# A change to a kernel

A Trainium2 kernel in raw Bass. Each change is traced through the code before it is run; then its result is given, and at the end why.

## The inputs

From the reference program:

~~~python
D_MODEL = 1024
BATCH = 1
SEQ = 128
DEPTH = 2
DEC_BATCH = 1
DEC_SEQ = 1024
PAST_LEN = 128
GRID_W = 64
N_MIXERS = 3
N_SC = len(range(0, DEPTH, N_MIXERS))
N_MLA = len(range(1, DEPTH, N_MIXERS))
N_HY = len(range(2, DEPTH, N_MIXERS))
D_FF = 4 * D_MODEL
MOD_CHUNKS = 6
EPS = 1e-6
N_HEADS = 16
QK_NOPE = 64
ROPE_DIM = 32
AXIS_ROPE = ROPE_DIM // 2
QK_DIM = QK_NOPE + ROPE_DIM
V_DIM = 64
Q_RANK = 384
KV_RANK = 256
ROPE_THETA = 10000.0
Q_BLOCK = 128
HY_EMB = 33
HY_BANDS = (HY_EMB - 1) // 2
HY_ORDER = 64
HY_TARGET = 1e-2
HY_FAST = 0.3
HY_SLOW = 1.5
kernel_name = 'hybrid_conv_mla_hyena_diffusion_step'
F32 = jnp.float32
~~~

The reference program's inputs, by name, type and shape:

~~~text
x_prompt: float32 [1, 128, 1024]
x_sample: float32 [1, 1024, 1024]
cache_ckv: float32 [1, 1, 128, 256]
cache_kpe: float32 [1, 1, 128, 32]
c: float32 [1, 1024]
c_ctx: float32 [1024]
norm1_g: float32 [2, 1024]
norm2_g: float32 [2, 1024]
mod_w: float32 [2, 1024, 6144]
mod_b: float32 [2, 6144]
mlp_w1: float32 [2, 1024, 4096]
mlp_w2: float32 [2, 4096, 1024]
sc_w_in: float32 [1, 1024, 3072]
sc_conv_w: float32 [1, 3, 1024]
sc_conv_b: float32 [1, 1024]
sc_w_out: float32 [1, 1024, 1024]
mla_w_dq: float32 [1, 1024, 384]
mla_q_norm_g: float32 [1, 384]
mla_w_uq: float32 [1, 384, 1536]
mla_w_dkv: float32 [1, 1024, 288]
mla_kv_norm_g: float32 [1, 256]
mla_w_ukv: float32 [1, 256, 2048]
mla_qn_g: float32 [1, 96]
mla_kn_g: float32 [1, 96]
mla_w_o: float32 [1, 1024, 1024]
hy_w_in: float32 [0, 1024, 3072]
hy_conv_w: float32 [0, 3, 3072]
hy_conv_b: float32 [0, 3072]
hy_f_w0: float32 [0, 33, 64]
hy_f_b0: float32 [0, 64]
hy_f_w1: float32 [0, 64, 64]
hy_f_b1: float32 [0, 64]
hy_f_w2: float32 [0, 64, 64]
hy_f_b2: float32 [0, 64]
hy_f_w3: float32 [0, 64, 2048]
hy_sin_freq: float32 [0, 64]
hy_bias: float32 [0, 1024]
hy_w_out: float32 [0, 1024, 1024]
~~~

## The kernel

This version passes the check below. Parts that the changes do not touch are left out, as marked.

~~~python
from contextlib import ExitStack
import concourse.bass as bass
from concourse import mybir
from concourse.alu_op_type import AluOpType as ALU
ACT = mybir.ActivationFunctionType
AX_X = mybir.AxisListType.X
F32 = mybir.dt.float32
F32R = mybir.dt.float32r
ds = bass.ds
P = 128
D = 1024
KT = D // P
NS, NP = 1024, 128
N = NS + NP
NT = N // P
TB = 384
BANK = 512
FF = 4 * D
HT = 4
CHUNKS = FF // (HT * P)
MODS = 6 * KT
FIRST_MODS = 2 * KT
MOD_SLOTS = 8
EPS = 1e-6
HEADS, NOPE, ROPE, QK, VD = 16, 64, 32, 96, 64
QR, KVR = 384, 256
QT, CT = QR // P, KVR // P
# ... lines 28 to 34 left out
WSLOT = 1024
LAYERS = 2
# ... lines 37 to 46 left out
MLP_BLOCKS = CHUNKS * BLOCKS_CHUNK
# ... lines 48 to 50 left out
B_LAT = B_MLP0 + MLP_BLOCKS
B_ATT = B_LAT + QT + CT + 1
# ... lines 53 to 72 left out
def block_stages(b):
    if B_ATT <= b < B_WO:
        return 0
    for start in (B_MLP0, B_MLP1):
        if start <= b < start + MLP_BLOCKS:
            return 1 if (b - start) % BLOCKS_CHUNK < HT else 2
    return 1
NORM_STAGES = {B_IN: 1, B_MLP0: 1, B_LAT: 1, B_ATT: 2, B_MLP1: 1}
# ... lines 81 to 85 left out
def attention_released(b):
    p, odd = divmod(b - B_ATT, 2)
# ... lines 88 to 90 left out
class Place:
    def __init__(self, **at):
        self.at, self.step, self.i = dict(at), {}, None
    def enter(self, i, **step):
        self.i, self.step, self.entered = i, step, dict(self.at)
    def leave(self, turns):
        for k, n in self.step.items():
            assert self.at[k] - self.entered[k] == n, (k, self.at[k] - self.entered[k], n)
            self.at[k] = self.entered[k] + n * turns
        for k in self.at:
            assert k in self.step or self.at[k] == self.entered[k], k
        self.i, self.step = None, {}
    def count(self, key, back=0, f=lambda n: n):
        n = self.at[key] - back
        v = f(n)
        if self.i is None or not self.step.get(key):
            return v
        return self.i * (f(n + self.step[key]) - v) + v
def build(nc, T, outs):
    y_prompt, y_sample, new_ckv, new_kpe = outs
    with ExitStack() as ctx:
        def sem(name):
            return ctx.enter_context(nc.semaphore(name))
# ... lines 114 to 124 left out
        ones = new("ones", [P, P])
        trig = new("trig", [P, 2, NT, ROPE])
        eps = new("eps", [P, 1])
# ... lines 128 to 130 left out
        cond = new("cond", [P, KT, 2])
        cond_tmp = new("cond_tmp", [P, KT, 2])
        gain = new("gain", [P, 4, KT, 2])
        rstd = new("rstd", [P, N])
# ... lines 135 to 142 left out
        w_raw = [new(f"w_raw{s}", [P, WSLOT]) for s in range(2)]
        w_hi = [new(f"w_hi{s}", [P, WSLOT], F32R) for s in range(2)]
        w_lo = [new(f"w_lo{s}", [P, WSLOT], F32R) for s in range(2)]
        G0 = cursor[0]
        v32 = new("v32", [P, KT, N])
        hid_hi = at("hid_hi", [P, HT, N], F32R, G0)
        hid_lo = at("hid_lo", [P, HT, N], F32R, G0 + HT * N * 4)
        mod_first = at("mod_first", [P, MOD_SLOTS, WSLOT], F32, G0)
# ... lines 151 to 159 left out
        x_in = at("x_in", [P, NT, D], F32, H0)
        vec_in = at("vec_in", [P, 2, P], F32, H0 + NT * D * 4)
        y_out = at("y_out", [P, NT, D], F32, H0)
# ... lines 163 to 168 left out
        mod_raw = [new(f"mod_raw{s}", [P, WSLOT]) for s in range(2)]
        TW = N + 4
        tmp = [new(f"tmp{s}", [P, TW]) for s in range(4)]
# ... lines 172 to 183 left out
        for s in range(PR):
            p32.append(new(f"p32_{s}", [P, BANK]))
            p_lo.append(at(f"p_lo{s}", [P, BANK], F32R, cursor[0] - BANK * 4))
            p_hi.append(new(f"p_hi{s}", [P, BANK], F32R))
        sums = new("sums", [P, N])
# ... lines 189 to 193 left out
        ps = nc.alloc_psum_tensor("ps", [P, 8 * BANK], F32)
        def bank(k, n=BANK):
            return ps[:, k * BANK:k * BANK + n]
        def stage_ps(s):
            return ps[:, 3 * (s % 2) * BANK:3 * (s % 2 + 1) * BANK].rearrange("p (t n) -> p t n", t=3)[:, :, 0:TB]
        def parts(s, tile):
            v = stage_ps(s)
# ... lines 201 to 206 stand in the diff
            return k % 3 * BANK
        def pv_ps(g, rows_, n):
            return ps[rows_, (5 + g % 3) * BANK:(5 + g % 3) * BANK + n]
        SEGS = ((0, NS, 0), (NS, N, 1))
        w_loaded = [sem(f"w_loaded{s}") for s in range(2)]
        m_loaded = [sem(f"m_loaded{s}") for s in range(2)]
        mf_loaded = [sem(f"mf_loaded{s}") for s in range(MOD_SLOTS)]
        x_loaded = [sem(f"x_loaded{s}") for s in range(3)]
        w_hi_done = sem("w_hi_done")
# ... lines 216 to 221 stand in the diff
        gains_in = sem("gains_in")
        vec_loaded = sem("vec_loaded")
        turn_mm = sem("turn_mm")
        turn_out = sem("turn_out")
        cond_act = sem("cond_act")
        cond_ready = sem("cond_ready")
# ... lines 228 to 233 left out
        h_lo_done = sem("h_lo_done")
# ... lines 235 to 271 left out
        def _(sp):
            L = Place(b=0, m=FIRST_MODS)
            def load(*pieces):
                s = L.at["b"] % 2
                for piece in pieces:
                    sp.lower_ap_dma(piece[3])
                if L.i is not None or L.at["b"] >= 2:
                    sp.wait_ge(w_lo_done, L.count("b", 1))
                for off, kt, n, src in pieces:
                    dst = w_raw[s][:, off:off + kt * n].rearrange("p (k n) -> p k n", k=kt)
                    sp.dma_start(dst, src).then_inc(w_loaded[s], 16)
                L.at["b"] += 1
            def load_mod(l, col):
                s = L.at["m"] % 2
# ... lines 286 to 292 stand in the diff
            for name, src in (("norm1_g", T["norm1_g"].rearrange("l (m p) -> (l m) p", p=P)),
                              ("norm2_g", T["norm2_g"].rearrange("l (m p) -> (l m) p", p=P)),
                              ("conv_w", T["sc_conv_w"].rearrange("l w (m p) -> (l w m) p", p=P)),
                              ("conv_b", T["sc_conv_b"].rearrange("l (m p) -> (l m) p", p=P)),
# ... lines 297 to 301 left out
                sp.dma_start(vec_in[a:z, 1, :], src).then_inc(vec_loaded, 16)
            sp.dma_start(ident[:, :], T["ident"]).then_inc(const_in, 16)
            xs = T["x_sample"][0].rearrange("(t p) n -> p t n", p=P)
            for g in range(2):
                sp.dma_start(x_in[:, 4 * g:4 * g + 4, :], xs[:, 4 * g:4 * g + 4, :]).then_inc(x_loaded[g], 16)
            sp.dma_start(x_in[:, NS // P, :], T["x_prompt"][0]).then_inc(x_loaded[2], 16)
            for m in range(FIRST_MODS):
                if m >= MOD_SLOTS:
                    sp.wait_ge(mod_mm, m - MOD_SLOTS + 1)
                sp.dma_start(mod_first[:, m % MOD_SLOTS, :].rearrange("p (k n) -> p k n", k=KT),
                             mod_v[0][:, :, m * P:(m + 1) * P]).then_inc(mf_loaded[m % MOD_SLOTS], 16)
            sp.dma_start(trig[:, :, :, :], T["trig"]).then_inc(gains_in, 16)
            sp.dma_start(kpe[:, CACHE_K, :], T["cache_kpe"][0, 0]).then_inc(gains_in, 16)
            sp.dma_start(g_q[:, :], T["mla_qn_g"].to_broadcast([P, QK])).then_inc(gains_in, 16)
            sp.dma_start(g_k[:, :], T["mla_kn_g"].to_broadcast([P, QK])).then_inc(gains_in, 16)
            def load_in(f, m):
                for k, part in enumerate((1, 2, 0)):
                    load((0, KT, P, win_v[:, :, ds(f * P + part * D, P)]))
                    load_mod(0, m * P + k * P)
            load_in(0, FIRST_MODS)
            load_in(1, FIRST_MODS + 3)
            with sp.Fori(1, KT // 2) as i:
                L.enter(i - 1, b=6, m=6)
                for f in range(2):
                    load_in(i * 2 + f, i * 6 + (FIRST_MODS + 3 * f))
                L.leave(KT // 2 - 1)
            with sp.Fori(0, KT // 2) as i:
                L.enter(i, b=2, m=2)
# ... lines 330 to 332 left out
                L.leave(KT // 2)
            def load_mlp(l, mods):
                with sp.Fori(0, CHUNKS) as c:
                    L.enter(c, b=2 * HT, m=6 if mods else 0)
                    for k in range(2 * HT):
                        if k < HT:
                            load((0, KT, P, w1_v[l][:, :, ds(c * HT * P + k * P, P)]))
                        else:
                            load((0, HT, 2 * P, w2_v[l][:, ds(c * HT, HT), (k - HT) * 2 * P:(k - HT + 1) * 2 * P]))
                        if mods and k < 6:
                            load_mod(1, c * 6 * P + k * P)
                    L.leave(CHUNKS)
            load_mlp(0, True)
            if LAYERS > 1:
                for col in (0, P):
                    load((0, KT, P, dq_v[:, :, col:col + P]))
                sp.wait_ge(stage_done, stages_through(B_LAT - 1))
                sp.dma_start(cache_in[:, :], T["cache_ckv"][0, 0]).then_inc(cache_loaded, 16)
# ... lines 351 to 353 left out
                with sp.Fori(0, PAIRS) as p:
                    L.enter(p, b=2)
# ... lines 356 to 359 left out
                    L.leave(PAIRS)
                load(*[(a * P, z - a, P, wo_v[:, a:z, 0:P]) for a, z in ((0, 3), (3, 6), (6, KT))])
                load((0, KT, P, wo_v[:, :, P:2 * P]))
                sp.wait_ge(sums_used, 3 + 3 * PAIRS)
                sp.dma_start(x[:, :, :], x_dram).then_inc(x_back, 16)
                with sp.Fori(1, KT // 2) as i:
                    L.enter(i - 1, b=2)
                    for j in range(2):
                        load((0, KT, P, wo_v[:, :, ds(i * 2 * P + j * P, P)]))
                    L.leave(KT // 2 - 1)
                load_mlp(1, False)
            for t in range(NT):
                sp.wait_ge(turn_out, TURNS - 2 * NT + 2 * t + 2)
                dst = y_prompt[0] if t == NT - 1 else y_sample[0, t * P:(t + 1) * P, :]
                sp.dma_start(dst, y_out[:, t, :]).then_inc(y_stored, 16)
# ... lines 375 to 384 stand in the diff
                pool.tensor_tensor(w_lo[s][:, 0:words], w_raw[s][:, 0:words], w_hi[s][:, 0:words].bitcast(F32),
                                   ALU.subtract).then_inc(w_lo_done, 1)
                L.at["b"] += 1
            def split_pairs(n):
                with pool.Fori(0, n) as i:
                    L.enter(i, b=2)
                    split_lo()
                    split_lo()
                    L.leave(n)
            def p_low(head, j):
                n = NP if j == STEPS - 1 else BANK
                s = (head * STEPS + j) % PR
                pool.wait_ge(p_hi_done, A.count("j", -1))
# ... lines 398 to 404 stand in the diff
                done = {}
                for part, value, signal in ((v_hi[:, :, VD:2 * VD], 1.0, p_free), (v_lo[:, :, VD:2 * VD], 0.0, p_free),
                                            (qT_lo[0][QK:QROWS, :], 0.0, p_free),
                                            (qT_lo[1][QK:QROWS, :], 0.0, arena_ready),
# ... lines 409 to 414 left out
                split_lo(block_words(B_ATT))
                split_lo(block_words(B_ATT + 1))
                split_lo(block_words(B_ATT))
                with pool.Fori(0, PAIRS - 1) as p:
                    L.enter(p, b=2)
                    A.enter(p, j=2 * STEPS)
                    for head in range(2):
                        for j in range(STEPS):
                            p_low(head, j)
                            if j == SPLIT_AT:
                                split_lo(block_words(B_ATT + 1) if head == 0 else WSLOT)
                    A.leave(PAIRS - 1)
                    L.leave(PAIRS - 1)
# ... lines 428 to 430 left out
                split_lo()
                split_pairs((B_END - B_WO - 2) // 2)
        @block.scalar
        def _(act):
            L = Place(b=0, s=2, hid=0)
            C = dict(sq=0, acc=0, t=0, h=0)
            A = Place(j=0, u=0, r=0, p=0)
            def split_hi(words=WSLOT):
# ... lines 439 to 441 left out
                if B_ATT <= b - 2 < B_WO:
                    act.wait_ge(unit_done, L.count("b", 2, attention_released))
                elif L.i is not None or b >= 2:
# ... lines 445 to 447 left out
            def rms(src, n, width):
                for j in range(n):
                    before = C["acc"] + (max(j - 2, 1) if j >= 2 else 0)
                    if before:
                        act.wait_ge(acc_done, before)
                    act.activation(tmp[j % 2][:, 0:N], src(j), ACT.Square, scale=width ** -0.5).then_inc(sq_done, 1)
                C["acc"] += n - 1
                act.wait_ge(stage_done, L.at["s"] - 1)
                act.activation(cols3(rstd[:, :]), stage_ps(L.at["s"]), ACT.Sqrt, bias=eps[:, 0:1]).then_inc(stage_free, 1)
                L.at["s"] += 1
            def norm(layer, which):
                act.wait_ge(stage_free, L.at["s"])
                rms(lambda j: x[:, j, :], KT, D)
                shift = layer * MODS + 3 * which * KT
                for j in range(KT):
                    act.wait_ge(t_done, C["t"] + 1)
                    for a, z, c in SEGS:
                        ins = act.activation(h_hi[:, j, a:z], tmp[j % 2][:, a:z], ACT.Identity,
                                             bias=mod[:, shift + j, c:c + 1])
                    ins.then_inc(h_hi_done, 1)
                    C["t"] += 1
# ... lines 469 to 471 left out
            def out_blocks(apart=False):
# ... lines 473 to 479 left out
                with act.Fori(0, n) as i:
                    L.enter(i, b=2, s=2)
                    two()
                    L.leave(n)
            def chunk(last=False):
                for k in range(2 * HT):
                    if not (last and k == 2 * HT - 1):
                        split_hi()
                    if k < HT:
                        act.wait_ge(stage_done, L.count("s", 1))
                        act.activation(cols3(tmp[0][:, 0:N]), stage_ps(L.at["s"]), ACT.Relu).then_inc(relu_done, 1)
                        L.at["s"] += 1
                        act.wait_ge(stage_free, L.count("s"))
                        act.activation(hid_hi[:, k, :], tmp[1][:, 0:N], ACT.Copy).then_inc(hid_hi_done, 1)
# ... lines 494 to 496 left out
            def mlp(last=False):
                n = CHUNKS - 1 if last else CHUNKS
                with act.Fori(0, n) as c:
                    L.enter(c, b=2 * HT, s=3 * HT, hid=HT)
                    chunk()
                    L.leave(n)
                if last:
                    chunk(True)
            act.wait_ge(turn_out, 2)
            for k, name in enumerate(("c", "c_ctx")):
                a, z = VEC[name]
                ins = act.activation(cond_tmp[:, :, k], vec[:, a:z], ACT.Exp, scale=-1.0)
            ins.then_inc(cond_act, 1)
            act.wait_ge(turn_out, 2 + 2 * NT)
            split_hi()
            norm(0, 0)
            def in_blocks():
                for k in range(6):
                    split_hi()
                    if k % 3 == 0:
                        act.wait_ge(stage_done, L.count("s", 1))
                        act.wait_ge(stage_free, L.count("s"))
                        act.activation(cols3(tmp[0][:, 0:N]), stage_ps(L.at["s"]), ACT.Copy).then_inc(stage_free, 1)
                    L.at["s"] += 1
            with act.Fori(0, KT // 2) as i:
                L.enter(i, b=6, s=6)
                in_blocks()
                L.leave(KT // 2)
            act.wait_ge(stage_free, L.at["s"])
            split_rows(v32)
            out_blocks()
            norm(0, 1)
            mlp(last=LAYERS == 1)
            if LAYERS > 1:
                norm(1, 0)
                for k in range(QT + CT + 1):
                    split_hi(block_words(L.at["b"]))
                    L.at["s"] += 1
                    if k == 0:
                        act.wait_ge(h_lo_done, 4 * KT)
                        act.dma_start(x_dram, x[:, :, :]).then_inc(x_spilled, 16)
                act.wait_ge(stage_free, L.at["s"])
                rms(lambda j: ql[:, j, :], QT, QR)
# ... lines 540 to 543 left out
                rms(lambda j: ckv[:, j, 0:N], CT, KVR)
# ... lines 545 to 555 left out
                def v_units(k):
                    for a, z in groups(KTILES, 4):
                        b0 = unit_ps(k)
                        unit_high(v_cols(v_hi, a, z), ps[:, b0:b0 + (z - a) * 2 * VD].rearrange(
                            "p (t h n) -> p t h n", h=2, n=VD))
                        k += 1
                def turn_units(k, s):
                    for dst, tiles in ((qT_hi[s], NT), (kT_hi[s], KTILES)):
                        for a, z in groups(tiles, 4):
                            b0 = unit_ps(k)
                            unit_high(dst[0:QK, a * P:z * P], ps[0:QK, b0:b0 + (z - a) * P])
                            k += 1
                def token_rstd():
                    act.wait_ge(ssq_done, A.count("r", -1))
                    act.activation(r_tok[:, :], ssq[:, :], ACT.Sqrt, bias=eps[:, 0:1]).then_inc(r_root, 1)
                    A.at["r"] += 1
                def step(head, j):
                    n = NP if j == STEPS - 1 else BANK
# ... lines 574 to 581 left out
                def output(head, qb, p):
                    n = NP if qb == 2 else BANK
                    g = head * 3 + qb
                    to, of = (slice(h * VD, h * VD + VD) for h in (head, 1 - head))
                    cols = slice(qb * BANK, qb * BANK + n)
# ... lines 587 to 591 left out
                    act.activation(sums[to, cols], pv_ps(g, of, n), ACT.Copy).then_inc(o_free, 1)
                def pair(last, p):
                    for pos in range(2 * STEPS):
# ... lines 595 to 609 left out
                        if j == SPLIT_AT and not last:
                            split_hi(block_words(B_ATT + 1) if head == 0 else WSLOT)
# ... lines 612 to 618 left out
                split_hi(block_words(B_ATT + 1))
# ... lines 620 to 622 left out
                split_hi(block_words(B_ATT))
                A.at["u"] += U_MAX
                with act.Fori(0, PAIRS - 1) as p:
                    L.enter(p, b=2)
                    A.enter(p, j=2 * STEPS, u=U_PAIR, r=1, p=1)
                    pair(False, p)
                    A.leave(PAIRS - 1)
                    L.leave(PAIRS - 1)
# ... lines 631 to 634 left out
                norm(1, 1)
                mlp(last=True)
        @block.tensor
        def _(pe):
            L = Place(b=0, s=2, m=0, hid=0)
            C = dict(turn=0, acc=0, h=0)
            def three(outs, k, first, last, lhs, rhs):
                ins = None
                for n, (a, b) in enumerate(((0, 0), (0, 1), (1, 0))):
# ... lines 644 to 646 left out
            def stage(w0, tiles, src, ready=None):
                s, slot = L.at["s"], L.at["b"] % 2
                pe.wait_ge(stage_free, L.count("s", 1))
# ... lines 650 to 662 left out
                weights()
                stage(lambda k: k * P, KT, (h_hi, h_lo), ready)
                L.at["b"] += 1
            def h_ready(base):
                return lambda k: pe.wait_ge(h_lo_done, base + k + 1)
# ... lines 668 to 683 stand in the diff
                    pe.wait_ge(turn_out, out_free)
                for k, (src, rows_) in enumerate(pieces):
                    ins = pe.transpose(ps[:, b * BANK + k * P:b * BANK + k * P + rows_], src, ident[0:rows_, 0:rows_])
                ins.then_inc(turn_mm, 1)
                C["turn"] += 1
            def sum_squares(n):
# ... lines 690 to 696 stand in the diff
                L.at["s"] += 1
            def mlp(mods):
                hb = C["h"]
                with pe.Fori(0, CHUNKS) as c:
                    L.enter(c, b=2 * HT, s=3 * HT, m=6 if mods else 0, hid=HT)
                    for k in range(2 * HT):
                        if k < HT:
                            h_block(h_ready(hb) if k == 0 else None)
                        else:
                            weights()
                            for half in range(2):
                                def hid_ready(t):
                                    pe.wait_ge(hid_lo_done, L.count("hid", -t - 1))
                                stage(lambda t: t * 2 * P + half * P, HT, (hid_hi, hid_lo),
                                      hid_ready if k == HT and half == 0 else None)
                            L.at["b"] += 1
                        if mods and k < 6:
                            mod_next()
                    L.at["hid"] += HT
                    L.leave(CHUNKS)
            pe.wait_ge(vec_loaded, 16 * 9)
            pe.wait_ge(const_in, 16)
            turn([(vec_in[0:2 * MODS, 0, :], 2 * MODS)], 0)
            turn([(vec_in[0:VROWS, 1, :], VROWS)], 0)
            for t in range(NT):
                pe.wait_ge(x_loaded[t // 4], 16)
                for g in range(2):
# ... lines 724 to 733 stand in the diff
                    h_block(h_ready(0) if k == 0 else None)
                    mod_next()
                L.leave(KT // 2)
            C["h"] = KT
            def out_blocks(mods):
                with pe.Fori(0, KT // 2) as i:
                    L.enter(i, b=2, s=2, m=2 if mods else 0)
                    for k in range(2):
                        h_block(h_ready(C["h"]) if k == 0 else None)
                        if mods:
                            mod_next()
                    L.leave(KT // 2)
                C["h"] += KT
            out_blocks(True)
            sum_squares(KT)
            mlp(True)
            C["h"] += KT
            if LAYERS > 1:
                sum_squares(KT)
# ... lines 753 to 755 left out
                pe.wait_ge(mod_done, 2 * MODS)
                pe.wait_ge(cache_loaded, 16)
                turn([(cache_in[:, k * P:(k + 1) * P], P) for k in range(CT)], C["turn"] - 1)
                pe.wait_ge(stage_free, L.at["s"])
                for a, z in groups(NT, 4):
                    turn([(kpe_t[:, t * P:(t + 1) * P], P) for t in range(a, z)], C["turn"] - 1)
                sum_squares(QT)
                sum_squares(CT)
                pe.wait_ge(t_done, 3 * KT + QT + CT)
                turn([(ckv[:, k, NS:N], P) for k in range(CT)], C["turn"] - 1)
                A = Place(j=0, u=0, g=0, m=0, tok=0)
                C["h"] += QT + CT
                pe.wait_ge(h_lo_done, C["h"])
                pe.wait_ge(stage_free, L.at["s"])
                pe.wait_ge(arena_ready, 2)
                def unit(k):
                    back = 0 if k == 0 else 2
                    if A.i is not None or A.at["u"] > back:
# ... lines 774 to 778 left out
                def qk_units(k):
                    weights()
                    for a, z in groups(NT, 2):
                        b0 = unit(k)
                        for t in range(a, z):
                            out = ps[:, b0 + (t - a) * 2 * QK:b0 + (t - a + 1) * 2 * QK]
# ... lines 785 to 792 left out
                def kv_units(k, slot, w0):
                    for a, z in groups(KTILES, 4):
                        b0 = unit(k)
                        for t in range(a, z):
                            out = ps[:, b0 + (t - a) * 2 * VD:b0 + (t - a + 1) * 2 * VD].rearrange(
# ... lines 798 to 807 left out
                def turn_units(k, head):
                    pe.wait_ge(tok_ready, A.count("tok"))
                    for src, tiles in ((q_tok, NT), (k_tok, KTILES)):
                        for a, z in groups(tiles, 4):
                            b0 = unit(k)
                            for t in range(a, z):
                                ins = pe.transpose(ps[0:QK, b0 + (t - a) * P:b0 + (t - a + 1) * P],
# ... lines 815 to 817 left out
                def max_tile(s, t):
                    if t == 0:
                        pe.wait_ge(unit_free, A.count("u"))
                    if A.i is not None or A.at["m"] > 0:
                        pe.wait_ge(max_free, A.count("m"))
                    keys = [(PROMPT_K * P, P, 0)] if t == NT - 1 else [
                        (0, BANK, 0), (BANK, BANK, BANK), (CACHE_K * P, P, 2 * BANK)]
                    for c0, n, b0 in keys:
                        ins = pe.matmul(ps[:, b0:b0 + n], qT_hi[s][0:QK, t * P:(t + 1) * P],
# ... lines 827 to 829 left out
                def max_unit(k):
                    pe.wait_ge(max_free, A.count("m"))
                    b0 = unit(k)
                    unit_end(pe.transpose(ps[0:NT, b0:b0 + P], row_max[:, :], ident[:, :]))
# ... lines 834 to 897 left out
                with pe.Fori(0, PAIRS - 1) as p:
                    L.enter(p, b=2)
                    A.enter(p, j=2 * STEPS, u=U_PAIR, g=6, m=2 * NT, tok=1)
                    pair(False)
                    A.leave(PAIRS - 1)
                    L.leave(PAIRS - 1)
                pair(True)
                out_blocks(False)
                sum_squares(KT)
                mlp(False)
            pe.wait_ge(stage_free, L.at["s"])
# ... lines 909 to 913 left out
        def _(dve):
            L = Place(b=0, s=2, m=0, hid=0)
            S = Place(n=0)
            C = dict(turn=0, sq=0, t=0, h=0, acc=0)
            def own(ins):
# ... lines 919 to 924 stand in the diff
                dve.tensor_scalar(mod[:, ds(index, 1), :].rearrange("p a c -> p (a c)"), bank(b, 2),
                                  mod_bias[:, ds(index, 1)], None, ALU.add).then_inc(mod_done, 1)
                L.at["m"] += 1
            def turn_out_(outs):
                b = 6 + C["turn"] % 2
                dve.wait_ge(turn_mm, C["turn"] + 1)
                ins = outs(b * BANK)
                ins.then_inc(turn_out, 1)
                C["turn"] += 1
            def add_squares(n):
                for j in range(1, n):
                    dve.wait_ge(sq_done, C["sq"] + j + 1)
                    a = tmp[0] if j == 1 else tmp[2]
                    dve.tensor_tensor(tmp[2][:, 0:N], a[:, 0:N], tmp[j % 2][:, 0:N], ALU.add).then_inc(acc_done, 1)
                    C["acc"] += 1
                    dve.wait_ge(acc_done, C["acc"])
                C["sq"] += n
            def root():
# ... lines 943 to 949 stand in the diff
                g0 = VEC["norm1_g" if which == 0 else "norm2_g"][0] + layer * KT
# ... lines 951 to 958 stand in the diff
                        dve.wait_ge(h_lo_done, C["h"])
                    for a, z, c in SEGS:
                        ins = dve.scalar_tensor_tensor(tmp[j % 2][:, a:z], x[:, j, a:z], gain[:, n, j, c:c + 1],
                                                       rstd[:, a:z], ALU.mult, ALU.mult)
                    ins.then_inc(t_done, 1)
                    C["t"] += 1
                scaled(0)
                for j in range(KT):
                    if j + 1 < KT:
                        scaled(j + 1)
                    C["h"] += 1
                    dve.wait_ge(t_done, C["t"] - (1 if j + 1 < KT else 0))
                    dve.wait_ge(h_hi_done, C["h"])
                    for a, z, c in SEGS:
                        ins = dve.scalar_tensor_tensor(h_lo[:, j, a:z], tmp[j % 2][:, a:z],
                                                       mod[:, shift + j, c:c + 1], h_hi[:, j, a:z].bitcast(F32),
                                                       ALU.add, ALU.subtract)
                    ins.then_inc(h_lo_done, 1)
            def low_rows(dst, src, hi, n):
                for j in range(n):
                    C["h"] += 1
                    dve.wait_ge(h_hi_done, C["h"])
                    dve.tensor_tensor(dst[:, j, :], src[:, j, :], hi[:, j, :].bitcast(F32),
                                      ALU.subtract).then_inc(h_lo_done, 1)
            def residual(j, gate):
                dve.wait_ge(stage_done, L.count("s", 1))
                dve.wait_ge(stage_free, L.count("s"))
                tile = x[:, ds(j, 1), :].rearrange("p a n -> p (a n)")
                for v, xt, c in parts(L.at["s"], tile):
                    ins = dve.scalar_tensor_tensor(xt, v, mod[:, ds(gate, 1), c:c + 1].rearrange("p a c -> p (a c)"), xt,
                                                   ALU.mult, ALU.add)
                ins.then_inc(stage_free, 1)
                L.at["s"] += 1
            def out_blocks(layer, mods):
# ... lines 993 to 1007 stand in the diff
                            if k == 0:
                                dve.wait_ge(stage_free, L.count("s"))
                            else:
                                dve.wait_ge(hid_lo_done, L.count("hid"))
                            dve.scalar_tensor_tensor(cols3(tmp[1][:, 0:N]), stage_ps(L.at["s"]), 0.0,
                                                     cols3(tmp[0][:, 0:N]), ALU.max, ALU.mult).then_inc(stage_free, 1)
                            L.at["s"] += 1
                            dve.wait_ge(stage_free, L.count("s"))
                            dve.wait_ge(hid_hi_done, L.count("hid", -1))
                            dve.tensor_tensor(hid_lo[:, k, :], tmp[1][:, 0:N], hid_hi[:, k, :].bitcast(F32),
                                              ALU.subtract).then_inc(hid_lo_done, 1)
                            L.at["hid"] += 1
                        else:
                            for half in range(2):
                                j = (k - HT) * 2 + half
                                residual(j, gate + j)
                        if mods and k < 6:
                            mod_out(c * 6 + (MODS + k))
                    L.leave(CHUNKS)
            turn_out_(lambda b: dve.tensor_copy(mod_bias[:, :], ps[:, b:b + 2 * MODS]))
            turn_out_(lambda b: dve.tensor_copy(vec[:, :], ps[:, b:b + VROWS]))
            dve.wait_ge(cond_act, 1)
            own(dve.tensor_scalar(cond_tmp[:, :, :], cond_tmp[:, :, :], 1.0, None, ALU.add))
            own(dve.reciprocal(cond_tmp[:, :, :], cond_tmp[:, :, :]))
            for k, name in enumerate(("c", "c_ctx")):
                a, z = VEC[name]
                ins = dve.tensor_tensor(cond[:, :, k], cond_tmp[:, :, k], vec[:, a:z], ALU.mult)
            ins.then_inc(cond_ready, 1)
            for t in range(NT):
# ... lines 1037 to 1045 stand in the diff
                ins = dve.memset(pad[:, c:c + 1], 0.0)
            own(ins)
            taps, bias0 = VEC["conv_w"][0], VEC["conv_b"][0]
            W2 = N + 2
            with dve.Fori(0, KT // 2) as i:
# ... lines 1051 to 1058 stand in the diff
                           pad[:, 1 + 2 * TB:1 + NS], pad[:, NS + 3:N + 3]]
                    for o, (v, g, _) in zip(dst, parts(L.at["s"], tmp[0])):
                        ins = dve.tensor_tensor(o, v, g, ALU.mult)
# ... lines 1062 to 1067 stand in the diff
                                          vec[:, ds(i * 2 + (bias0 + f), 1)], ALU.mult, ALU.add))
                    for w in (1, 2):
                        own(dve.scalar_tensor_tensor(tmp[2][:, 0:W2], pad[:, w:w + W2], col[w], tmp[2][:, 0:W2],
                                                     ALU.mult, ALU.add))
                    dve.wait_ge(stage_done, L.count("s", 1))
                    out = v32[:, ds(i * 2 + f, 1), :].rearrange("p a n -> p (a n)")
                    cv = [tmp[2][:, 0:2 * TB].rearrange("p (t n) -> p t n", t=2), tmp[2][:, 2 * TB:NS],
                          tmp[2][:, NS + 2:W2]]
                    for c, (v, o, _) in zip(cv, parts(L.at["s"], out)):
                        ins = dve.tensor_tensor(o, v, c, ALU.mult)
                    ins.then_inc(stage_free, 1)
                    L.at["s"] += 1
                    mod_out(i * 6 + (FIRST_MODS + 3 * f + 2))
                S.leave(KT // 2)
                L.leave(KT // 2)
            low_rows(h_lo, v32, h_hi, KT)
            out_blocks(0, True)
            norm(0, 1)
            mlp(0, True)
            if LAYERS > 1:
                norm(1, 0)
                for dst in [ql[:, j, :] for j in range(QT)] + [ckv[:, j, 0:N] for j in range(CT)] + [kpe_t[:, :]]:
                    dve.wait_ge(stage_done, L.at["s"] - 1)
                    dve.tensor_copy(cols3(dst), stage_ps(L.at["s"])).then_inc(stage_free, 1)
                    L.at["s"] += 1
                turn_out_(lambda b: dve.tensor_copy(ckv[:, :, N:KEYS], ps[:, b:b + CT * P].rearrange(
                    "p (k n) -> p k n", k=CT)))
                for a, z in groups(NT, 4):
                    turn_out_(lambda b: dve.tensor_copy(kpe[:, a:z, :], ps[:, b:b + (z - a) * P].rearrange(
                        "p (k n) -> p k n", k=z - a)[:, :, P - ROPE:P]))
                def latent_norm(t, n, cols, g0, hi, lo):
                    add_squares(n)
                    root()
                    for j in range(n):
                        dve.scalar_tensor_tensor(t[:, j, 0:N], t[:, j, 0:N], vec[:, g0 + j:g0 + j + 1], rstd[:, :],
                                                 ALU.mult, ALU.mult).then_inc(t_done, 1)
# ... lines 1104 to 1108 left out
                turn_out_(lambda b: dve.tensor_copy(ckv_out[:, :], ps[:, b:b + KVR]))
# ... lines 1110 to 1113 left out
                def gains(g, tiles):
                    return g[:, NOPE:QK].unsqueeze(1).to_broadcast([P, tiles, ROPE])
                dve.tensor_tensor(rot_cos[:, :, :], trig[:, 0, :, :], gains(g_q, NT), ALU.mult)
                for s in range(2):
                    ins = dve.tensor_tensor(halves(rot_sin[:, :, :])[:, :, :, s, :], halves(trig[:, 1, :, :])[:, :, :, s, :],
                                            halves(gains(g_q, NT))[:, :, :, 1 - s, :], ALU.mult)
                dve.tensor_tensor(g_qk[:, :], g_q[:, 0:NOPE], g_k[:, 0:NOPE], ALU.mult)
                own(dve.tensor_tensor(kpe_rot[:, :, :], kpe[:, :, :], gains(g_k, KTILES), ALU.mult))
                dve.tensor_tensor(rot_a[:, :, :], kpe_rot[:, 0:NT, :], trig[:, 0, :, :], ALU.mult)
                for s in range(2):
                    ins = dve.tensor_tensor(halves(rot_b[:, :, :])[:, :, :, s, :],
                                            halves(kpe_rot[:, 0:NT, :])[:, :, :, 1 - s, :],
                                            halves(trig[:, 1, :, :])[:, :, :, s, :], ALU.mult)
                own(ins)
                own(dve.tensor_tensor(kpe_rot[:, 0:NT, :], rot_a[:, :, :], rot_b[:, :, :], ALU.add))
                dve.wait_ge(arena_ready, 2)
                for t in range(KTILES):
                    ins = dve.tensor_tensor_reduce(junk[:, :, :].rearrange("p a n -> p (a n)")[:, t * ROPE:(t + 1) * ROPE],
                                                   kpe[:, t, :], kpe[:, t, :], 1.0 / QK, 0.0, ALU.mult,
                                                   ALU.add, kpe_sq[:, t:t + 1])
                own(ins)
                dve.wait_ge(new_stored, 32)
                A = Place(j=0, u=0, g=0, m=0, r=0)
# ... lines 1137 to 1144 left out
                def v_units(k):
                    for a, z in groups(KTILES, 4):
                        b0 = unit_ps(k)
                        unit_low(v_cols(v_lo, a, z), ps[:, b0:b0 + (z - a) * 2 * VD].rearrange(
                            "p (t h n) -> p t h n", h=2, n=VD), v_cols(v_hi, a, z))
                        k += 1
                def turn_units(k, s):
                    for hi, lo, tiles in ((qT_hi[s], qT_lo[s], NT), (kT_hi[s], kT_lo[s], KTILES)):
                        for a, z in groups(tiles, 4):
                            b0 = unit_ps(k)
                            unit_low(lo[0:QK, a * P:z * P], ps[0:QK, b0:b0 + (z - a) * P], hi[0:QK, a * P:z * P])
                            k += 1
                def qk_units(k, before=None):
                    for i, (a, z) in enumerate(groups(NT, 2)):
                        if before is not None and i in (1, 3):
# ... lines 1160 to 1162 left out
                        unit_out(dve.tensor_copy(q_tok[:, a:z, :, :].rearrange("p t h n -> p (t h n)"),
                                                 ps[:, b0:b0 + (z - a) * 2 * QK]))
                        k += 1
                    if before is not None:
                        over_sums(2, before)
                    for a, z in groups(KTILES, 4):
                        dve.wait_ge(unit_done, A.count("u", -1))
                        b0 = unit_ps(k)
                        unit_out(dve.tensor_copy(k_tok[:, a:z, :, 0:NOPE], ps[:, b0:b0 + (z - a) * 2 * NOPE].rearrange(
                            "p (t h n) -> p t h n", h=2, n=NOPE)))
                        k += 1
                def squares(lo, hi):
                    for i in range(lo, min(hi, 2 * NT + 2 * KTILES)):
# ... lines 1176 to 1180 left out
                        ins = dve.tensor_tensor_reduce(junk[:, i - lo, 0:n], row, row, 1.0 / QK, 0.0, ALU.mult, ALU.add,
                                                       ssq[:, i:i + 1])
                    own(ins)
                def squares_end():
                    k = ssq[:, 2 * NT:].rearrange("p (t h) -> p t h", h=2)
                    dve.tensor_tensor(k, k, kpe_sq[:, :].unsqueeze(2).to_broadcast([P, KTILES, 2]),
                                      ALU.add).then_inc(ssq_done, 1)
                def rotate_and_scale():
                    for h in range(2):
                        qr = q_tok[:, :, h, NOPE:QK]
                        dve.tensor_tensor(rot_a[:, :, :], qr, rot_cos[:, :, :], ALU.mult)
                        for s in range(2):
                            ins = dve.tensor_tensor(halves(rot_b[:, :, :])[:, :, :, s, :], halves(qr)[:, :, :, 1 - s, :],
                                                    halves(rot_sin[:, :, :])[:, :, :, s, :], ALU.mult)
                        own(ins)
                        own(dve.tensor_tensor(qr, rot_a[:, :, :], rot_b[:, :, :], ALU.add))
# ... lines 1197 to 1210 left out
                def max_out(t):
                    n = NP if t == NT - 1 else NS + P
                    dve.wait_ge(max_mm, A.count("m", -1))
                    dve.tensor_reduce(row_max[:, t:t + 1], ps[:, 0:n], AX_X, ALU.max).then_inc(max_free, 1)
# ... lines 1215 to 1222 left out
                def over_sums(qb, p):
# ... lines 1224 to 1227 left out
                    dve.tensor_tensor(o, o, sums[:, cols], ALU.mult).then_inc(sums_used, 1)
# ... lines 1229 to 1252 left out
                for qb in range(3):
                    dve.memset(sums[:, qb * BANK:min((qb + 1) * BANK, N)], 1.0).then_inc(sums_used, 1)
# ... lines 1255 to 1280 left out
            dve.wait_ge(stage_free, L.at["s"])
# ... lines 1282 to 1323 left out
~~~

## The check

Each version is built for the chip and then run in the instruction-level simulator with its race detector on. The run must end, and the outputs must be finite and agree with the reference within bounds. A version can fail by a data race, a semaphore race, a deadlock, NaN or inf, wrong values, a read of memory that it has not written, or a refusal by the build. The simulator fills memory that was never written with NaN and refuses most reads of bytes that still belong to an earlier tile. The race detector takes semaphore waits and drains, with what follows from them, as order. Queue order serves between TensorE's matmuls and transposes, except in the row-tile case below; on another engine it does not order a compute instruction's write after an earlier compute instruction's read, whatever the distance. It also counts as data races, when nothing orders them, two engines on one PSUM bank and 32-partition quadrant, reads included; two matmuls from different row tiles of one tiling mode into one bank and quadrant; and two Pool instructions in which different Q7 cores both read or both write the same 16 partitions, the cores being counted from each operand's start partition. A wait on an engine's compute instruction covers its earlier compute instructions. Most reads of SBUF or PSUM bytes last written under another tensor's name are refused, padding included.

## Change 1, to the kernel above

~~~diff
--- before.py
+++ after.py
@@ -201,6 +201,8 @@
             return [(v[:, 0:2, :], tile[:, 0:2 * TB].rearrange("p (t n) -> p t n", t=2), 0),
                     (v[:, 2, 0:NS - 2 * TB], tile[:, 2 * TB:NS], 0),
                     (v[:, 2, NS - 2 * TB:TB], tile[:, NS:N], 1)]
+        mod_prod = tmp[3][:, 0:WSLOT]
+        mod_part = rstd[:, 0:2 * P].rearrange("p (c n) -> p c n", c=2)
         def cols3(tile):
             return tile.rearrange("p (t n) -> p t n", t=3)
         def unit_ps(k):
@@ -216,6 +218,8 @@
         w_lo_done = sem("w_lo_done")
         mod_mm = sem("mod_mm")
         mod_done = sem("mod_done")
+        mod_product = sem("mod_product")
+        mod_reduced = sem("mod_reduced")
         stage_done = sem("stage_done")
         stage_free = sem("stage_free")
         const_in = sem("const_in")
@@ -286,7 +290,7 @@
                 src = mod_v[l][:, :, ds(col, P)]
                 sp.lower_ap_dma(src)
                 if L.i is not None or L.at["m"] >= FIRST_MODS + 2:
-                    sp.wait_ge(mod_mm, L.count("m", 1))
+                    sp.wait_ge(mod_reduced, L.count("m", FIRST_MODS))
                 sp.dma_start(mod_raw[s][:, :].rearrange("p (k n) -> p k n", k=KT), src).then_inc(m_loaded[s], 16)
                 L.at["m"] += 1
             sp.dma_start(vec_in[0:2 * MODS, 0, :], T["mod_b"].rearrange("l (m p) -> (l m) p", p=P)).then_inc(vec_loaded, 16)
@@ -375,10 +379,11 @@
             sp.wait_ge(y_stored, 16 * NT)
         @block.gpsimd
         def _(pool):
-            L = Place(b=0)
+            L = Place(b=0, m=FIRST_MODS)
             A = Place(j=0)
-            pool.memset(ones[:, :], 1.0).then_inc(stage_free, 1)
-            pool.memset(eps[:, :], EPS).then_inc(stage_free, 1)
+            pool.memset(ones[:, 0:P // 2], 1.0).then_inc(stage_free, 1)
+            pool.memset(ones[:, P // 2:P], 1.0).then_inc(stage_free, 1)
+            pool.memset(eps[:, :], EPS).then_inc(mod_reduced, 1)
             def split_lo(words=WSLOT):
                 s = L.at["b"] % 2
                 pool.wait_ge(w_hi_done, L.count("b", -1))
@@ -398,7 +403,29 @@
                 pool.tensor_tensor(p_lo[s][:, 0:n], p32[s][:, 0:n], p_hi[s][:, 0:n].bitcast(F32),
                                    ALU.subtract).then_inc(p_lo_done, 1)
                 A.at["j"] += 1
-            split_pairs((B_ATT if LAYERS > 1 else B_LAT) // 2)
+            def mod_products():
+                m = L.at["m"]
+                raw = mod_raw[m % 2][:, :].rearrange("p (k n) -> p k n", k=KT)
+                pool.wait_ge(m_loaded[m % 2], L.count("m", 0, lambda n: 16 * ((n - FIRST_MODS) // 2 + 1)))
+                pool.wait_ge(mod_reduced, L.count("m", FIRST_MODS - 1))
+                for c, out in enumerate((mod_prod.rearrange("p (k n) -> p k n", k=KT), raw)):
+                    ins = pool.tensor_tensor(out, raw, cond[:, :, c:c + 1].to_broadcast([P, KT, P]), ALU.mult)
+                ins.then_inc(mod_product, 1)
+                L.at["m"] += 1
+            def blocks(turns, n, mods):
+                with pool.Fori(0, turns) as i:
+                    L.enter(i, b=n, m=mods)
+                    for k in range(n):
+                        split_lo()
+                        if k < mods:
+                            mod_products()
+                    L.leave(turns)
+            pool.wait_ge(cond_ready, 1)
+            blocks(KT // 2, 6, 6)
+            blocks(KT // 2, 2, 2)
+            blocks(CHUNKS, 2 * HT, 6)
+            if LAYERS > 1:
+                split_pairs((B_ATT - B_LAT) // 2)
             if LAYERS > 1:
                 pool.wait_ge(h_lo_done, 4 * KT + QT + CT)
                 pool.wait_ge(x_spilled, 16)
@@ -668,16 +695,21 @@
             def mod_tile(raw, loaded, count):
                 b = 6 + L.at["m"] % 2
                 pe.wait_ge(loaded, count)
-                if L.i is not None or L.at["m"] >= 2:
-                    pe.wait_ge(mod_done, L.count("m", 1))
+                if L.at["m"] >= 2:
+                    pe.wait_ge(mod_done, L.at["m"] - 1)
                 for k in range(KT):
                     ins = pe.matmul(bank(b, 2), raw[:, k * P:(k + 1) * P], cond[:, k, :], start=k == 0, stop=k == KT - 1)
                 ins.then_inc(mod_mm, 1)
                 L.at["m"] += 1
             def mod_next():
-                m = L.at["m"]
-                mod_tile(mod_raw[m % 2], m_loaded[m % 2],
-                         L.count("m", 0, lambda n: 16 * ((n - FIRST_MODS) // 2 + 1)))
+                pe.wait_ge(mod_reduced, L.count("m", FIRST_MODS - 2))
+                pe.wait_ge(mod_done, L.count("m", 1))
+                b = 6 + L.at["m"] % 2
+                for c in range(2):
+                    ins = pe.matmul(ps[:, b * BANK + c:b * BANK + c + 1], mod_part[:, c, :], ones[:, 0:1],
+                                    start=True, stop=True)
+                ins.then_inc(mod_mm, 1)
+                L.at["m"] += 1
             def turn(pieces, out_free):
                 b = 6 + C["turn"] % 2
                 if out_free > 0:
@@ -690,7 +722,7 @@
                 s = L.at["s"]
                 C["acc"] += n - 1
                 pe.wait_ge(acc_done, C["acc"])
-                pe.wait_ge(stage_free, s - 1)
+                pe.wait_ge(stage_free, max(s - 1, 2))
                 for t in range(3):
                     ins = pe.matmul(stage_ps(s)[:, t, :], ones[:, :], tmp[2][:, t * TB:(t + 1) * TB], start=True, stop=True)
                 ins.then_inc(stage_done, 1)
@@ -724,10 +756,9 @@
                     turn([(x_in[:, t, (4 * g + k) * P:(4 * g + k + 1) * P], P) for k in range(4)], C["turn"] - 1)
             pe.wait_ge(cond_ready, 1)
             pe.wait_ge(turn_out, C["turn"])
+            sum_squares(KT)
             for m in range(FIRST_MODS):
                 mod_tile(mod_first[:, m % MOD_SLOTS, :], mf_loaded[m % MOD_SLOTS], 16 * (m // MOD_SLOTS + 1))
-            pe.wait_ge(stage_free, 2)
-            sum_squares(KT)
             with pe.Fori(0, KT // 2) as i:
                 L.enter(i, b=6, s=6, m=6)
                 for k in range(6):
@@ -919,6 +950,12 @@
                 ins.then_inc(dve_self, 1)
                 S.at["n"] += 1
                 dve.wait_ge(dve_self, S.count("n"))
+            def mod_reduce():
+                raw = mod_raw[L.at["m"] % 2][:, :]
+                dve.wait_ge(mod_product, L.count("m", FIRST_MODS - 1))
+                for c, prod in enumerate((mod_prod, raw)):
+                    ins = dve.tensor_reduce(mod_part[:, c, :], prod.rearrange("p (k n) -> p n k", k=KT), AX_X, ALU.add)
+                ins.then_inc(mod_reduced, 1)
             def mod_out(index):
                 dve.wait_ge(mod_mm, L.count("m", -1))
                 b = 6 + L.at["m"] % 2
@@ -943,7 +980,7 @@
                 L.at["s"] += 1
                 dve.wait_ge(stage_free, L.at["s"])
                 own(dve.reciprocal(rstd[:, :], rstd[:, :]))
-            def norm(layer, which):
+            def norm(layer, which, sums=True):
                 n = 2 * layer + which
                 scale = layer * MODS + (3 * which + 1) * KT
                 dve.wait_ge(mod_done, scale + KT)
@@ -951,8 +988,9 @@
                 gv = vec[:, g0:g0 + KT].unsqueeze(2).to_broadcast([P, KT, 2])
                 own(dve.scalar_tensor_tensor(gain[:, n, :, :], mod[:, scale:scale + KT, :], 1.0, gv,
                                              ALU.add, ALU.mult))
-                add_squares(KT)
-                root()
+                if sums:
+                    add_squares(KT)
+                    root()
                 shift = layer * MODS + 3 * which * KT
                 def scaled(j):
                     if C["h"]:
@@ -993,15 +1031,20 @@
                 with dve.Fori(0, KT // 2) as i:
                     L.enter(i, s=2, m=2 if mods else 0)
                     for k in range(2):
+                        if mods:
+                            mod_reduce()
                         residual(i * 2 + k, i * 2 + (layer * MODS + 2 * KT + k))
                         if mods:
                             mod_out(i * 2 + (5 * KT + k))
                     L.leave(KT // 2)
             def mlp(layer, mods):
                 gate = layer * MODS + 5 * KT
+                dve.wait_ge(h_lo_done, C["h"])
                 with dve.Fori(0, CHUNKS) as c:
                     L.enter(c, s=3 * HT, hid=HT, m=6 if mods else 0)
                     for k in range(2 * HT):
+                        if mods and k < 6:
+                            mod_reduce()
                         if k < HT:
                             dve.wait_ge(stage_done, L.count("s", 1))
                             dve.wait_ge(relu_done, L.count("hid", -1))
@@ -1037,9 +1080,11 @@
                 for g in range(2):
                     turn_out_(lambda b: dve.tensor_copy(x[:, 4 * g:4 * g + 4, t * P:(t + 1) * P],
                                                         ps[:, b:b + 4 * P].rearrange("p (k n) -> p k n", k=4)))
+            add_squares(KT)
+            root()
             for m in range(FIRST_MODS):
                 mod_out(m)
-            norm(0, 0)
+            norm(0, 0, False)
             pad = tmp[1]
             dve.wait_ge(h_lo_done, C["h"])
             for c in (0, NS + 1, NS + 2, N + 3):
@@ -1051,8 +1096,10 @@
                 L.enter(i, s=6, m=6)
                 S.enter(i, n=6)
                 for f in range(2):
+                    mod_reduce()
                     L.at["s"] += 1
                     mod_out(i * 6 + (FIRST_MODS + 3 * f))
+                    mod_reduce()
                     dve.wait_ge(stage_done, L.count("s", 1))
                     dve.wait_ge(stage_free, L.count("s"))
                     dst = [pad[:, 1:1 + 2 * TB].rearrange("p (t n) -> p t n", t=2),
@@ -1062,6 +1109,7 @@
                     ins.then_inc(stage_free, 1)
                     L.at["s"] += 1
                     mod_out(i * 6 + (FIRST_MODS + 3 * f + 1))
+                    mod_reduce()
                     dve.wait_ge(stage_free, L.count("s"))
                     col = [vec[:, ds(i * 2 + (taps + w * KT + f), 1)] for w in range(3)]
                     own(dve.tensor_scalar(tmp[2][:, 0:W2], pad[:, 0:W2], col[0],
~~~

### Trace

1. Diff in order.
   - New views: `mod_prod` (tmp[3], 1024 words) and `mod_part` (rstd[:, 0:256]).
   - New semaphores: `mod_product`, `mod_reduced`.
   - `load_mod` waits on `mod_reduced` instead of `mod_mm`.
   - Pool start: `ones` is set in two halves (`stage_free` +2), and the `eps` memset now increments `mod_reduced`.
   - Pool gains `mod_products` and `blocks`, plus a wait on `cond_ready`.
   - PE: `mod_tile` uses static waits, and `mod_next` does two 1-column matmuls into bank 6 or 7. `sum_squares` waits for at least 2, and the first one moves ahead of the 16 mod tiles.
   - DVE: `mod_reduce` is added in the conv loop, `out_blocks` and `mlp`. The first `add_squares`/`root` move ahead of the `mod_out`s, and `mlp` gains a wait on `h_lo_done`.

2. Counts of `mod_reduced`. The eps memset gives 1. For m=16, Pool waits 16-15=1, DVE waits `mod_product` 1 and raises `mod_reduced` to 2, and PE waits 16-14=2. For m=18, SP waits 18-16=2, the reduction of tile 16, which used the same slot. A middle tile, m=40, has Pool at 25, PE at 26 and SP at 24. For the last tile, m=95, Pool waits 80 and PE waits 81. The total is 1+80=81. Every value is reachable and monotone. DVE's first increment follows Pool's wait for 1, so the mixed producers of this semaphore are ordered.

3. Is the tile total right? Conv has 4 trips of 6 = 24, out has 4 of 2 = 8, and mlp has 8 of 6 = 48, which makes 80 = 96-16. The Pool loops `blocks(4,6,6)`, `blocks(4,2,2)` and `blocks(8,8,6)` match. Blocks are 24+8+64=96, then `(B_ATT - B_LAT)//2` = 3 pairs for the QT+CT+1=6 blocks. This closes.

4. Can the loops deadlock? In conv trip 0, Pool does split 0 and product 16, DVE reduces, PE multiplies after h_block 0, and DVE's `mod_out` drains it. Product 17 needs reduction 16, which needs no later block. In mlp, the next chunk's product needs the k=5 reduction, which follows the k=4 residuals, and these need only blocks 0 to 4. The moved `sum_squares` needs `acc_done`, which DVE supplies through the moved `add_squares` before `mod_out(0)`. No cycle appears.

5. `mod_part` reuse. DVE's next reduction follows `mod_out`, which waited on `mod_mm` for the previous PE reads. ACT rewrites rstd in a later `rms` only after `stage_done` of `sum_squares`, which PE issues after its `mod_next` reads. DVE's own reads of rstd in `scaled` precede the first conv reduction behind `dve.wait_ge(h_lo_done, C["h"])`, and `mlp` has the same wait added. The overwrite is ordered.

6. `mod_next` arithmetic: `mod_part[:, c, :]` is [128,128] as lhsT and `ones[:, 0:1]` is the moving operand, so each column gets the partition sum. `start=True` for column 1 clears written-bits in the bank but keeps column 0's data, as the Trainium skill's PSUM page says. Values are right. Pool operands are all SBUF.

7. Who orders `eps` before its first reader? The reader is ACT's `act.activation(cols3(rstd[:, :]), ..., ACT.Sqrt, bias=eps[:, 0:1])` in `norm(0, 0)`. Before the change, the eps memset carried the second `stage_free` increment, and `act.wait_ge(stage_free, L.at["s"])` with s=2 covered it. Now 2 is reached by the two `ones` halves, which come before the eps memset on Pool. A wait covers earlier instructions, not the later eps one.

8. Is there another path to it? ACT then waits `acc_done` (from DVE, fed by ACT squares) and `stage_done` >= 1. That comes from the moved `sum_squares`, whose waits are `acc_done`, `cond_ready`, `turn_out` and `stage_free` >= 2. None descends from the eps memset. `split_hi()` for block 0 skips the `b >= 2` wait. `mod_reduced` is new and all its waiters are in the diff: SP from m=18, Pool's products, and PE's `mod_next`. PE's `mod_next` comes after the first `sum_squares`. Pool's first `w_lo_done` follows eps, but nothing ACT needs before Sqrt waits for it. The left-out `split_hi` lines cannot wait on an eps signal other than this new semaphore or later Pool work. The eps write and the Sqrt read are unordered. In time the memset is very early, so the value would most likely be right, yet the detector counts order, not time.

9. Pool's in-place product. With c=0, `tensor_tensor(mod_prod, raw, ...)` reads raw. With c=1, the output is `raw` itself. No semaphore stands between them. The check's rule is that outside TensorE a queue does not order a write after an earlier read. The Trainium skill's GPSIMD page says that consecutive Pool instructions are no barrier between cores. Each core touches only its own 16 partitions here, so values would hold, but the write after the c=0 read is unordered by the stated rule. This is a second pair, from product 16 onward.

10. Other places. DVE reads `mod_prod` and raw after `mod_product`, whose increment on c=1 covers c=0. Pool rewrites `mod_prod` only after `mod_reduced` of the previous tile. SP refills raw after the reduction. `mod_tile` for m=2..15 waits `mod_done` m-1, which frees its bank. Any other uses of tmp[3] lie in left-out lines, and nothing rests on them.

11. Weighing: values, counts and progress hold. Two accesses lack order on every schedule. The earlier is ACT's Sqrt reading `eps` against Pool's memset, since the increment that used to cover it was moved to `mod_reduced`. The later is the in-place write of `mod_raw`. The forecast is a report from the race detector.

Verdict before the run: it fails with a data race (chance of passing: 6 in 100).

### Result

The version deadlocked.

~~~text
DeadlockException: Deadlock detected!
simulate(): machine quiescent with 19 timeline(s) still parked — deadlock:
  core 0 I-1155: parked on SemWait { wait: SyncWait { sync_type: semaphore, id: 100, ant_name: Some("w_loaded0"), wait_mode: sem_ge_imm, wait_value: Some(16), wait_reg: None }, receive_overhead_ns: 8 }
  core 0 I-153: parked on SemWait { wait: SyncWait { sync_type: semaphore, id: 117, ant_name: Some("mod_mm"), wait_mode: sem_ge_imm, wait_value: Some(1), wait_reg: None }, receive_overhead_ns: 0 }
  core 0 I-2487: parked on SemWait { wait: SyncWait { sync_type: semaphore, id: 132, ant_name: Some("acc_done"), wait_mode: sem_ge_imm, wait_value: Some(7), wait_reg: None }, receive_overhead_ns: 12 }
[cut]
~~~

## Trying a fix

The cut message shows `w_loaded0` at 16, `mod_mm` at 1 and `acc_done` at 7. SP waits for `mod_mm` 1 before loading tile 8 into `mod_first`, ahead of block 0. PE's moved `sum_squares(KT)` waits for KT - 1 = 7 sums before its first `mod_tile`. The sums need ACT's squares in `norm(0, 0)`, but the preceding `split_hi()` likely waits for block 0, hence `w_loaded0`. Moving `sum_squares` closed the cycle. A repair must release the squares without block 0; swapping ACT's two calls keeps the early sum and the load order. Steps 7 and 8 name a race hidden behind this, and step 9 names a second pair. The `eps` memset must precede the counted `stage_free` increments, and Pool gets a wait between its two products, with `mod_product` counted twice per tile.

~~~diff
--- before.py
+++ after.py
@@ -382,7 +382,7 @@
             L = Place(b=0, m=FIRST_MODS)
             A = Place(j=0)
+            pool.memset(eps[:, :], EPS).then_inc(mod_reduced, 1)
             pool.memset(ones[:, 0:P // 2], 1.0).then_inc(stage_free, 1)
             pool.memset(ones[:, P // 2:P], 1.0).then_inc(stage_free, 1)
-            pool.memset(eps[:, :], EPS).then_inc(mod_reduced, 1)
             def split_lo(words=WSLOT):
                 s = L.at["b"] % 2
@@ -410,6 +410,8 @@
                 pool.wait_ge(mod_reduced, L.count("m", FIRST_MODS - 1))
                 for c, out in enumerate((mod_prod.rearrange("p (k n) -> p k n", k=KT), raw)):
-                    ins = pool.tensor_tensor(out, raw, cond[:, :, c:c + 1].to_broadcast([P, KT, P]), ALU.mult)
-                ins.then_inc(mod_product, 1)
+                    if c == 1:
+                        pool.wait_ge(mod_product, L.count("m", FIRST_MODS, lambda n: 2 * n + 1))
+                    pool.tensor_tensor(out, raw, cond[:, :, c:c + 1].to_broadcast([P, KT, P]),
+                                       ALU.mult).then_inc(mod_product, 1)
                 L.at["m"] += 1
             def blocks(turns, n, mods):
@@ -536,6 +538,6 @@
             ins.then_inc(cond_act, 1)
             act.wait_ge(turn_out, 2 + 2 * NT)
+            norm(0, 0)
             split_hi()
-            norm(0, 0)
             def in_blocks():
                 for k in range(6):
@@ -953,5 +955,5 @@
             def mod_reduce():
                 raw = mod_raw[L.at["m"] % 2][:, :]
-                dve.wait_ge(mod_product, L.count("m", FIRST_MODS - 1))
+                dve.wait_ge(mod_product, L.count("m", FIRST_MODS - 1, lambda n: 2 * n))
                 for c, prod in enumerate((mod_prod, raw)):
                     ins = dve.tensor_reduce(mod_part[:, c, :], prod.rearrange("p (k n) -> p n k", k=KT), AX_X, ALU.add)
~~~

`norm(0, 0)` needs no weight block, so its squares release PE, the sixteen modulation tiles and then SP. `stage_free` 2 now covers the earlier `eps` memset. For tile 16 Pool waits for `mod_product` 1 and DVE for 2; the last tile gives 159 and 160. The next tile's increment follows the reduction. Left-out users of `tmp[3]`, if any, or an unseen order that the early split supplied, are the main risk, but the printed counts close. Chance of passing: 77 in 100.

The patched version passed the check.

The run confirms that the cycle is gone; the version was not run on a chip. "A repair must release the squares without block 0" is false: SP could load block 0 earlier. So is "must precede": the `eps` memset could itself raise `stage_free`. The block wait guessed at left-out lines. By step 9, Pool's added wait orders more than the values of this same-core pair need.

## Why change 1 failed

Each engine issues in its own order and stops at an unmet wait; this comes from the code. The Trainium skill's hang page names unsatisfiable semaphore waits as a cause of hangs, so a chip would hang too. Before the change PE ran the sixteen tiles first and DVE drained them before `norm(0, 0)`, so SP could reach block 0 while ACT waited. DVE's moved `add_squares` is the fourth edge, ahead of its `mod_out` loop.

The trace in hindsight. Step 4 went wrong. It says `sum_squares` "needs `acc_done`, which DVE supplies through the moved `add_squares`" and "No cycle appears". It stopped at DVE and never asked what ACT does before its first square. Step 8 named `split_hi()` but checked only its `b >= 2` wait, not its need for loaded weights. The printed order points to the cycle: `split_hi()` stands before `norm(0, 0)`, and SP's `mod_first` waits stand before `load_in(0, FIRST_MODS)`.

Steps 7 and 8 on `eps` follow from the printed lines: neither `stage_free` increment covered its memset. No run reported that race. The patched version removes it, since `stage_free` 2 then includes the earlier `eps` memset.

Step 9's pair was not reported by a run either. The step itself noted that each core stays on its own partitions, so values would hold. The patched version puts a wait there, which leaves open whether the check would have reported the pair.

Of step 11's "values, counts and progress hold", the claim of progress falls with step 4; nothing shown refutes the counts of steps 2 and 3. The verdict was right that the version fails and wrong about the kind: the run ended in a deadlock, not in a race report.

To carry over. When a change moves a wait ahead of work that another engine waits for, such as work that frees load slots, follow that wait back through every engine to the first instruction of the producer. Include the loads which that producer's engine waits for beforehand, and the order in which the DMA queue issues them.
